# A change to a kernel

A Trainium2 kernel in Tile for eight cores. Each change is traced through the code before it is run; then its result is given, and at the end why.

## The inputs

From the reference program:

~~~python
D_MODEL = 1024
BATCH = 1
SEQ = 256
DEPTH = 2
N_BRANCHES = 4
BRANCH_WIDTH = D_MODEL // N_BRANCHES
MOBA_HEADS = 4
MOBA_HEAD_DIM = BRANCH_WIDTH // MOBA_HEADS
MOBA_BLOCK = 256
MOBA_TOPK = 3
Q_BLOCK = 128
CONV_WIDTH = 3
POOL_WINDOWS = (2, 4, 8, 16)
POOL_GROUP = BRANCH_WIDTH // len(POOL_WINDOWS)
DIFF_HEADS = 4
DIFF_V_DIM = BRANCH_WIDTH // DIFF_HEADS
DIFF_QK_DIM = DIFF_V_DIM // 2
REL_BUCKETS = 32
REL_MAX_DIST = 128
N_ATTN_HEADS = MOBA_HEADS + DIFF_HEADS
N_MIX_SLICES = 10
W_IN_WIDTH = N_MIX_SLICES * BRANCH_WIDTH + N_BRANCHES * D_MODEL
D_FF_DENSE = 2816
N_EXPERTS = 8
TOP_K_EXPERTS = 2
D_FF_EXPERT = 3584
N_DENSE = (DEPTH + 1) // 2
N_MOE = DEPTH // 2
RMS_EPS = 1e-6
SUBLN_EPS = 1e-5
NEG_INF = -1e30
kernel_name = "hybrid_moba_conv_pool_diffattn_moe"
_drawn_inputs = setup_float32
def setup_float32(seed: int = 0) -> dict:
    key = jax.random.key(0)
    ks = jax.random.split(key, 20)
    def nrm(k, shape, scale):
        return jax.random.normal(k, shape, jnp.float32) * scale
    return {
        "x": nrm(ks[0], (BATCH, SEQ, D_MODEL), 1.0),
        "bias_table": nrm(ks[1], (REL_BUCKETS, N_ATTN_HEADS), 0.5),
        "mix_norm_g": 1.0 + nrm(ks[2], (DEPTH, D_MODEL), 0.05),
        "w_in": nrm(ks[3], (DEPTH, D_MODEL, W_IN_WIDTH), D_MODEL ** -0.5),
        "conv_w": nrm(ks[4], (DEPTH, CONV_WIDTH, BRANCH_WIDTH), CONV_WIDTH ** -0.5),
        "pool_w": nrm(ks[5], (DEPTH, len(POOL_WINDOWS), POOL_GROUP, POOL_GROUP), POOL_GROUP ** -0.5),
        "pool_scale": 1.0 + nrm(ks[6], (DEPTH, BRANCH_WIDTH), 0.1),
        "diff_lambda": nrm(ks[7], (DEPTH, 4, DIFF_QK_DIM), 0.1),
        "diff_subln_g": 1.0 + nrm(ks[8], (DEPTH, DIFF_V_DIM), 0.05),
        "branch_proj": nrm(ks[9], (DEPTH, N_BRANCHES, BRANCH_WIDTH, D_MODEL), BRANCH_WIDTH ** -0.5),
        "w_out": nrm(ks[10], (DEPTH, D_MODEL, D_MODEL), D_MODEL ** -0.5),
        "ffn_norm_g": 1.0 + nrm(ks[11], (DEPTH, D_MODEL), 0.05),
        "dense_w1": nrm(ks[12], (N_DENSE, D_MODEL, D_FF_DENSE), D_MODEL ** -0.5),
        "dense_w3": nrm(ks[13], (N_DENSE, D_MODEL, D_FF_DENSE), D_MODEL ** -0.5),
        "dense_w2": nrm(ks[14], (N_DENSE, D_FF_DENSE, D_MODEL), D_FF_DENSE ** -0.5),
        "moe_router": nrm(ks[15], (N_MOE, D_MODEL, N_EXPERTS), D_MODEL ** -0.5),
        "moe_w1": nrm(ks[16], (N_MOE, N_EXPERTS, D_MODEL, D_FF_EXPERT), D_MODEL ** -0.5),
        "moe_w3": nrm(ks[17], (N_MOE, N_EXPERTS, D_MODEL, D_FF_EXPERT), D_MODEL ** -0.5),
        "moe_w2": nrm(ks[18], (N_MOE, N_EXPERTS, D_FF_EXPERT, D_MODEL), D_FF_EXPERT ** -0.5),
        "final_norm_g": 1.0 + nrm(ks[19], (D_MODEL,), 0.05),
    }
def setup_float32(seed=0):
    import zlib
    import numpy as np
    out = dict(_drawn_inputs(seed))
    spreads = {}
    factors = {}
    for name, (base, spread) in spreads.items():
        noise = np.random.default_rng([zlib.crc32(name.encode()), seed]).standard_normal(out[name].shape)
        drawn = base * np.exp(spread * noise) if base else spread * noise
        out[name] = __import__('jax').numpy.asarray(drawn.astype(out[name].dtype))
    for name, factor in factors.items():
        out[name] = (out[name] * factor).astype(out[name].dtype)
    return out
def setup_inputs():
    return {k: jnp.asarray(v).astype(jnp.bfloat16) for k, v in setup_float32(0).items()}
~~~

## The kernel

This version passes the check below. Parts that the changes do not touch are left out, as marked.

~~~python
import math
import numpy as np
import concourse.bass as bass
from concourse import mybir
AX = ("core_a", "core_b", "hbm")
BF = mybir.dt.bfloat16
HF = mybir.dt.float16
F32 = mybir.dt.float32
FR = mybir.dt.float32r
ACT = mybir.ActivationFunctionType
ALU = mybir.AluOpType
X = mybir.AxisListType.X
RG = [list(range(8))]
NT = 256
CAP = 104
EPS = 1e-6
SUBLN_EPS = 1e-5
NEG = -1e30
def input_shard_spec():
    return {
        "bias_table": (None, AX),
        "conv_w": (None, None, AX),
# ... lines 23 to 36 left out
def _bucket(d):
    n = np.maximum(d, 0)
    nf = np.maximum(n, 16).astype(np.float32)
    large = 16 + (np.log(nf / np.float32(16)) / np.float32(math.log(8.0)) * np.float32(16)).astype(np.int32)
    large = np.minimum(large, 31)
    return np.where(n < 16, n, large)
# ... lines 43 to 72 left out
    c128 = np.zeros((128, 3, 128), np.float32)
# ... lines 74 to 76 left out
    c128 = c128.reshape(128, 384)
    iota = np.broadcast_to(np.arange(1, 153, dtype=np.float32), (128, 152)).copy()
    return oh, pm, cst, c128, iota, li
def kernel(tc, ins, outs):
    import ml_dtypes
    nc = tc.nc
    V, S, T, G, SY = nc.vector, nc.scalar, nc.tensor, nc.gpsimd, nc.sync
# ... lines 84 to 92 left out
    KB = 1024
    W0 = 112 * KB
    with tc.sbuf_pool(name="wp", bufs=1) as wp, tc.sbuf_pool(name="cp", bufs=1) as cp, \
# ... lines 96 to 98 left out
        def ps(shape, dtype=F32):
            cnt[0] += 1
            n = 1
            for q in shape[1:]:
                n *= q
            t = pp.tile([128, 2048 // mybir.dt.size(dtype)], dtype, tag="ps", name=f"ps{cnt[0]}")
            v = t[0:shape[0], 0:n]
            if len(shape) == 3:
                v = v.rearrange("p (a b) -> p a b", a=shape[1])
            return v
        def tmp(shape, dtype, tag, pool=None):
            cnt[0] += 1
            return (pool or ap).tile(shape, dtype, tag=tag, name=f"{tag}_{cnt[0]}")
        places = {}
        tops = {"early": 88 * KB, "mix": 88 * KB, "ffn": 88 * KB, "moe": 88 * KB, "setup": 110 * KB}
        def region(phase):
            def alloc(shape, dtype, tag):
                n = mybir.dt.size(dtype)
                for q in shape[1:]:
                    n *= q
                n = (n + 31) // 32 * 32
                key = (phase, tag)
                if key not in places:
                    places[key] = tops[phase]
                    tops[phase] += n
                    assert tops[phase] <= (112 if phase == "setup" else 110) * KB, (phase, tag, tops)
                cnt[0] += 1
                return wp.tile(shape, dtype, name=f"{tag}_{cnt[0]}", offset=places[key])
            return alloc
        early, mix, ffn, moe, setup = (region(p) for p in ("early", "mix", "ffn", "moe", "setup"))
        def after(dma, inst):
            tc.add_manual_dep(dma.ins, inst.ins.name, mybir.DependencyInfo(mybir.DependencyClass.Sync, mybir.DependencyReason.DATA), reason="pace")
        xin = early([128, 2, 1024], BF, "xin")
        xv = ins["x"][0].rearrange("(i p) d -> p i d", p=128)
        for i in range(2):
            SY.dma_start(out=xin[:, i, :], in_=xv[:, i, :])
        c128 = cp.tile([128, 3, 128], BF, name="c128")
        S.dma_start(out=c128[:], in_=c128_d[:, :].rearrange("p (a b) -> p a b", a=3))
        ident, tri, flipm = (c128[:, j, :] for j in range(3))
        prm = early([32, 128], BF, "prm")
        V.memset(prm[:], 0.0)
        S.dma_start(out=prm[0:8, :], in_=ins["mix_norm_g"][0].rearrange("(k p) -> k p", p=128))
        ohs = early([33, 512], BF, "ohs")
        G.dma_start(out=ohs[:], in_=oh_d[:, :])
        tcol = early([33, 1], BF, "tcol")
        V.memset(tcol[32:33, :], NEG)
        G.dma_start(out=tcol[0:32, :], in_=ins["bias_table"][:, :])
        prm2 = setup([32, 128], BF, "prm2")
        V.memset(prm2[:], 0.0)
        G.dma_start(out=prm2[1:3, :], in_=ins["ffn_norm_g"][:, :])
# ... lines 149 to 151 left out
        G.dma_start(out=prm2[12:14, 0:64], in_=ins["diff_subln_g"][:, :])
        dl = setup([128, 2, 4, 32], BF, "dl")
        G.dma_start(out=dl[:], in_=ins["diff_lambda"][:, :, :].rearrange("l a d -> (l a d)").partition_broadcast(128))
        identh = cp.tile([128, 128], HF, name="identh")
        G.tensor_copy(identh[:], ident)
        iota = cp.tile([128, 152], HF, name="iota")
        rt_b = cp.tile([128, 8], BF, name="rt_b")
        onesb = cp.tile([128, 128], BF, name="onesb")
        V.memset(onesb[:], 1.0)
        onesr = cp.tile([128, 128], FR, name="onesr")
        V.tensor_copy(onesr[:], onesb[:])
        mhalf = cp.tile([128, 2], F32, name="mhalf")
        V.memset(mhalf[:], -0.5)
        warm = cp.tile([128, 1], F32, name="warm")
        S.activation(warm[:], mhalf[:, 0:1], ACT.Exp)
        W = {}
        def w_tile(name, shape, off):
            W[name] = wp.tile(shape, BF, name=name, offset=off)
            return W[name]
        gate_on = [None]
        def ld(out, in_):
            d = SY.dma_start(out=out, in_=in_)
            if gate_on[0] is not None:
                after(d, gate_on[0])
        def mix_tiles(l, off):
            for nm, shape, n in (("wqk", [128, 8, 128], 2048), ("wvp", [128, 8, 128], 2048), ("wcv", [128, 8, 96], 1536),
                                 ("wg", [128, 4, 8, 128], 8192), ("pj", [128, 8, 128], 2048), ("wo", [128, 8, 128], 2048), ("pw", [128, 32], 64)):
                w_tile(f"{nm}{l}", shape, off)
                off += n
            return off
        def load_qkv(l, js=range(4)):
            w = ins["w_in"][l].rearrange("(k p) n -> p k n", p=128)
            base = (pid % 4) * 64 + (pid // 4) * 1792
            for j in js:
                if j < 3:
                    ld(W[f"wqk{l}"][:, :, 64 * j:64 * j + 64] if j < 2 else W[f"wvp{l}"][:, :, 0:64], w[:, :, bass.ds(base + 256 * j, 64)])
                else:
                    ld(W[f"wvp{l}"][:, :, 64:128], w[:, :, bass.ds((pid // 2) * 64 + 1536, 64)])
        def load_cv(l):
            w = ins["w_in"][l].rearrange("(k p) n -> p k n", p=128)
            for j in range(3):
                ld(W[f"wcv{l}"][:, :, 32 * j:32 * j + 32], w[:, :, bass.ds(pid * 32 + 768 + 256 * j, 32)])
            ld(W[f"pw{l}"][0:64, :], ins["pool_w"][l, 0])
        def load_g(l, bs):
            w = ins["w_in"][l].rearrange("(k p) n -> p k n", p=128)
            for b in bs:
                ld(W[f"wg{l}"][:, b, :, :], w[:, :, bass.ds(pid * 128 + 2560 + 1024 * b, 128)])
        def load_po(l):
            bp, pj = ins["branch_proj"][l], W[f"pj{l}"]
            for b, p0, h0, nr, nh in ((0, 0, 0, 4, 4), (3, 64, 0, 4, 4), (1, 0, 4, 8, 2), (2, 0, 6, 8, 2)):
                ld(pj[p0:p0 + 16 * nr, h0:h0 + nh, :], bp[b].rearrange("(q h) n -> q h n", h=nh))
            ld(W[f"wo{l}"][:], ins["w_out"][l].rearrange("(p k) n -> p k n", p=128))
        off = mix_tiles(0, W0)
        for nm, shape, n in (("d1", [128, 8, 352], 5632), ("d3", [128, 8, 352], 5632), ("d2", [128, 3, 1024], 6144)):
# ... lines 206 to 208 left out
        cst = cp.tile([128, 16], F32, name="cst")
        xo_b = setup([128, 2, 128], BF, "xo_b")
        PM = wp.tile([128, 2, 256], BF, name="PM", offset=W0 + 55 * KB)
        def first_small():
            SY.dma_start(out=cst[:], in_=cst_d[bass.ds(pid, 1), :, :].rearrange("a p n -> (a p) n"))
            SY.dma_start(out=PM[:], in_=pm_d[bass.ds(pid, 1), :, :].rearrange("a p (i t) -> (a p) i t", i=2))
            SY.dma_start(out=prm2[0:1, :], in_=ins["mix_norm_g"][1:2, bass.ds(pid * 128, 128)])
            SY.dma_start(out=xo_b[:], in_=xv[:, :, bass.ds(pid * 128, 128)])
# ... lines 217 to 222 left out
        SY.dma_start(out=rt_b[:], in_=ins["moe_router"][0])
        def load_d13(nm, src):
            ld(W[nm][:], ins[src][0].rearrange("(k p) n -> p k n", p=128))
        load_d13("d1", "dense_w1")
        ld(W["d2"][0:96, 2, :], ins["dense_w2"][0, 256:352])
        ld(W["d2"][:, 0, :], ins["dense_w2"][0, 0:128])
        mw1, mw3, mw2 = [None] * 7, [None] * 7, [None] * 7
        s1 = ins["moe_w1"][0, 0].rearrange("(k p) n -> p k n", p=128)
        s3 = ins["moe_w3"][0, 0].rearrange("(k p) n -> p k n", p=128)
        s2 = ins["moe_w2"][0, 0].rearrange("(f p) n -> p f n", p=128)
        def piece(which, q, h, p):
            lst, src, o = ((mw1, s1, 0), (mw2, s2, W0), (mw3, s3, 56 * KB))[which - 1]
            if lst[q] is None:
                shape = [128, 4, 1024] if which == 2 else [128, 8, 512]
                lst[q] = wp.tile(shape, BF, name=f"mw{which}_{q}", offset=o + 8 * KB * q)
            if which == 2:
                a, b = (0, 4) if p is None else (2 * p, 2 * p + 2)
                ld(lst[q][:, a:b, 512 * h:512 * h + 512], src[:, 4 * q + a:4 * q + b, 512 * h:512 * h + 512])
            else:
                a, b = (4 * h, 4 * h + 4) if p is None else (4 * h + 2 * p, 4 * h + 2 * p + 2)
                ld(lst[q][:, a:b, :], src[:, a:b, 512 * q:512 * q + 512])
        order = [(w, q, h, p) for q in range(7) for w in (1, 3) for h in range(2) for p in range(2)] + [(2, q, h, p) for h in range(2) for q in range(7) for p in range(2)]
        def moe_next(n):
            n = int(2 * n)
            while n:
                w, q, h, p = order.pop(0)
                if n > 1 and p == 0 and len(order) > 1:
                    order.pop(0)
                    piece(w, q, h, None)
                    n -= 2
                else:
                    piece(w, q, h, p)
                    n -= 1
        def at(inst):
            gate_on[0] = inst
        def load_d2(k):
            ld(W["d2"][:, k, :], ins["dense_w2"][0, 128 * k:128 * k + 128])
        def loads_conv(l):
            if l == 0:
                load_d2(1)
            else:
                moe_next(0.5)
        def loads_A(l):
            if l == 0:
                load_d13("d3", "dense_w3")
            else:
                moe_next(1.5)
        def loads_A2(l):
            if l == 0:
                load_qkv(1, (0,))
            else:
                moe_next(0.5)
        def loads_B(l):
            if l == 0:
                load_cv(1)
                load_qkv(1, (1,))
            else:
                moe_next(2.5)
        def loads_C():
            load_qkv(1, (2, 3))
            load_g(1, (1, 2, 0, 3))
            moe_next(2.5)
        def loads_D():
            load_po(1)
        def warm_pe(src, n):
            pd = ps([128, 256])
            for _ in range(n):
                T.matmul(pd, lhsT=identh[:], rhs=src, start=True, stop=True)
        order_guard = tc.manual_schedule(engines={mybir.EngineType.PE, mybir.EngineType.DVE, mybir.EngineType.Activation})
        order_guard.__enter__()
        ss = cp.tile([128, 2], F32, name="ss0")
        junk = early([128, 1024], BF, "junk")
        for i in range(2):
            S.activation(junk[:], xin[:, i, :], ACT.Square, scale=1.0 / 32, accum_out=ss[:, i:i + 1])
        px = [ps([128, 512], BF).rearrange("p (k t) -> p k t", k=2) for _ in range(4)]
        g0 = cp.tile([128, 8], F32, name="g0")
        for i in range(2):
            for k in range(8):
                T.transpose(px[k // 2][:, k % 2, 128 * i:128 * i + 128], xin[:, i, 128 * k:128 * k + 128], ident)
            if i == 0:
                pt = ps([128, 8], BF)
                T.transpose(pt, prm[0:8, :], ident[0:8, 0:8])
                V.tensor_copy(g0[:], pt)
        rtok = tmp([128, 2], F32, "rtok")
        XG = tmp([128, 8, 256], HF, "gath", gp)
        for k in range(8):
            if k in (2, 4, 7):
                S.activation(XG[:, k, :], px[k // 2][:, k % 2, :], ACT.Copy, scale=g0[:, k:k + 1])
            else:
                V.tensor_scalar(XG[:, k, :], px[k // 2][:, k % 2, :], g0[:, k:k + 1], None, op0=ALU.mult)
            if k == 0:
                V.tensor_scalar(ss[:], ss[:], EPS, None, op0=ALU.add)
                G.tensor_tensor(rtok[:], ss[:], mhalf[:], op=ALU.pow)
        pb = ps([1, 512])
        T.matmul(pb, lhsT=tcol[:], rhs=ohs[:], start=True, stop=True)
        brow = early([1, 512], BF, "brow")
        V.tensor_copy(brow[:], pb)
        BT = wp.tile([128, 2, 256], BF, name="BT", offset=W0 + 54 * KB)
# ... lines 321 to 324 left out
        def bcast(rtok):
            dg = tmp([128, 2, 128], FR, "dg")
            pR = ps([128, 256])
            V.tensor_scalar(dg[:, 0, :], ident, rtok[:, 0:1], None, op0=ALU.mult)
            S.activation(dg[:, 1, :], ident, ACT.Copy, scale=rtok[:, 1:2])
            for i in range(2):
                T.matmul(pR[:, 128 * i:128 * i + 128], lhsT=onesr[:], rhs=dg[:, i, :], start=True, stop=True)
            R = tmp([128, 256], F32, "R")
            S.copy(out=R[:], in_=pR)
            return R
        GM1, GF0, GF1, GFIN, CW, PSC, SLN = 0, 1, 2, 3, 4, 10, 12
        par = cp.tile([128, 32], F32, name="par")
        rt = cp.tile([128, 8], F32, name="rt")
        cdg = cp.tile([128, 2, 3, 32], HF, name="cdg")
        gsub = cp.tile([128, 2], F32, name="gsub")
        ls = cp.tile([128, 4], F32, name="ls")
        le = cp.tile([128, 4], F32, name="le")
        neglam = cp.tile([128, 2], F32, name="neglam")
        lamv = cp.tile([128, 2, 2], F32, name="lamv")
        V.memset(lamv[:], 1.0)
        xT = cp.tile([128, 256], F32, name="xT")
        xgo = cp.tile([128, 256], F32, name="xgo")
        gh = cp.tile([128, 4], F32, name="gh")
        lp = setup([128, 4, 32], F32, "lp")
        G.tensor_tensor(lp[:].rearrange("p (l a) d -> p l a d", l=2), dl[:, :, 0::2, :], dl[:, :, 1::2, :], op=ALU.mult)
        def params():
            pt = ps([128, 32], BF)
            T.transpose(pt, prm2[:], ident[0:32, 0:32])
            V.tensor_copy(par[:], pt)
            V.tensor_reduce(ls[:], lp[:], axis=X, op=ALU.add)
            S.activation(le[:], ls[:], ACT.Exp)
            for l in range(2):
                V.tensor_tensor(neglam[:, l:l + 1], le[:, 2 * l + 1:2 * l + 2], le[:, 2 * l:2 * l + 1], op=ALU.subtract)
                V.tensor_scalar(lamv[:, l, 1:2], neglam[:, l:l + 1], -lam_init[l], cst[:, 2:3], op0=ALU.add, op1=ALU.mult)
            for l in range(2):
                V.tensor_scalar(gsub[:, l:l + 1], par[:, SLN + l:SLN + l + 1], cst[:, 5 + l:6 + l], cst[:, 7:8], op0=ALU.mult, op1=ALU.add)
            for j in range(6):
                G.tensor_scalar(cdg[64:96, j // 3, j % 3, :], identh[64:96, 64:96], par[64:96, CW + j:CW + j + 1], None, op0=ALU.mult)
        def params2():
            V.tensor_scalar(gh[:], par[:, 0:4], 0.5, None, op0=ALU.mult)
            px = ps([128, 256], BF)
            for i in range(2):
                T.transpose(px[:, 128 * i:128 * i + 128], xo_b[:, i, :], ident)
            S.copy(out=xT[:], in_=px)
            G.tensor_scalar(xgo[:], xT[:], par[:, GF0:GF0 + 1], None, op0=ALU.mult)
            G.tensor_copy(rt[:], rt_b[:])
        def gather(src, pat="R p f -> S p R f", **kw):
            dst = tmp([128, 8, 256], HF, "gath", gp)
            how = "rearrange" if "p S f" in pat.split("->")[0] else "repeat"
            with tc.collective(replica_groups=RG, shared_outs=[dst[:]], sems=1) as cc:
                inc = cc.remote_dma_broadcast_einops(dst[:], src, remote_sem=cc.sems[0], **{how: pat}, **kw)
                cc.wait_inc(cc.sems[0], inc, acquire=[dst[:]])
            return dst
        def residual(psrc):
            V.scalar_tensor_tensor(xT[:], in0=psrc, scalar=0.5, in1=xT[:], op0=ALU.mult, op1=ALU.add)
        def scaled(out, psrc, gcol):
            return V.scalar_tensor_tensor(out, in0=psrc, scalar=gh[:, gcol:gcol + 1], in1=xgo[:], op0=ALU.mult, op1=ALU.add)
        def prescale(gcol):
            V.tensor_scalar(xgo[:], xT[:], par[:, gcol:gcol + 1], None, op0=ALU.mult)
        def norm_hop(psrc, gcol, gnext):
# ... lines 385 to 402 left out
            with tc.collective(replica_groups=RG, shared_outs=[xgT[:], rows[:]], sems=2) as cc:
                i1 = cc.remote_dma_broadcast_einops(xgT[:], xg[:], remote_sem=cc.sems[0], repeat="R p f -> S p R f")
                i2 = cc.remote_dma_broadcast_einops(rows[:], row[:], remote_sem=cc.sems[1], repeat="R p f -> S p R f")
                cc.wait_inc(cc.sems[0], i1, acquire=[xgT[:]])
                cc.wait_inc(cc.sems[1], i2, acquire=[rows[:]])
            prescale(gnext)
            rsum = tmp([128, 2], F32, "rsum")
# ... lines 410 to 413 left out
        def mixer(l, XG, R, rtok):
# ... lines 415 to 420 left out
            for k in range(8):
                if k == 4 * l:
                    R = bcast(rtok)
                T.matmul(pc, lhsT=wcv[:, k, :], rhs=XG[:, k, :], start=k == 0, stop=k == 7)
            Q = mix([64, 2, 256], HF, "Q")
            K = mix([64, 256], HF, "K")
# ... lines 427 to 438 left out
            E = [mix([128, 2, 128], HF, "E0"), mix([128, 2, 256], HF, "E1")]
# ... lines 440 to 456 left out
            def fill(n):
                for _ in range(min(n, len(todo))):
                    g, b, k = todo.pop(0)
                    if g == 1 and len(pg) == 1:
                        pg.append(ps([128, 2, 256]))
                    T.matmul(pg[g][:, b, :], lhsT=wg[:, ((1, 2), (0, 3))[g][b], k, :], rhs=XG[:, k, :], start=k == 0, stop=k == 7)
            def gate_act(g):
                z = mix([128, 2, 256], F32, f"z{g}")
                for b in range(2):
                    V.tensor_tensor(z[:, b, :], pg[g][:, b, :], R[:], op=ALU.mult)
                S.activation(th[:, 2 * g:2 * g + 2, :], z[:], ACT.Tanh, scale=0.5)
# ... lines 468 to 471 left out
            AT = [mix([128, 128], HF, "AT0"), mix([128, 2, 128], HF, "AT1")]
            VP = mix([128, 2, 128], HF, "VP")
# ... lines 474 to 512 left out
            py = ps([128, 256])
            T.matmul(py[96:128], lhsT=pw[0:64, :], rhs=plb[:], start=True, stop=True, tile_position=(0, 96))
            S.activation(mine[96:128, :], py[96:128], ACT.Copy, scale=par[96:128, PSC + l:PSC + l + 1])
            fill(8)
            dn = mix([128, 2, 128], HF, "dn")
            pn = ps([64, 256])
            for i in range(2):
                V.tensor_scalar(dn[:, i, :], identh[:], rr[:, i:i + 1], None, op0=ALU.mult)
                T.matmul(pn[:, 128 * i:128 * i + 128], lhsT=on[:, i, :], rhs=dn[:, i, :], start=True, stop=True)
            gA = V.tensor_scalar(mine[0:64, :], pn, gsub[0:64, l:l + 1], None, op0=ALU.mult)
            at(gA)
            loads_A(l)
            Y = tmp([128, 8, 256], HF, "gath", gp)
            parts = ((64, 96, 4, 6, 2), (96, 128, 6, 8, 2), (0, 64, 0, 4, 4))
            with tc.collective(replica_groups=RG, shared_outs=[Y[:]], sems=3) as cc:
                incs = [cc.remote_dma_broadcast_einops(Y[:, h0:h1, :], mine[p0:p1, :], remote_sem=sem, repeat="R (p h) f -> S (R p) h f", sizes={"h": nh})
                        for sem, (p0, p1, h0, h1, nh) in zip(cc.sems, parts)]
                for sem, inc, (_, _, h0, h1, _) in zip(cc.sems, incs, parts):
                    cc.wait_inc(sem, inc, acquire=[Y[:, h0:h1, :]])
            fill(32)
            gate_act(0)
# ... lines 534 to 538 left out
            def proj(b, slot, p0, p1, hs):
                for h in hs:
                    T.matmul(pps[slot], lhsT=pj[p0:p1, h, :], rhs=Y[p0:p1, h, :], start=h == hs[0], stop=h == hs[-1], tile_position=(p0, 0))
            mm = mix([128, 4, 256], HF, "mm")
            m2 = mix([128, 3, 256], HF, "m2")
            def weigh(a, b, src):
                return V.scalar_tensor_tensor(mm[:, a:b, :] if b > a + 1 else mm[:, a, :], in0=th[:, a:b, :] if b > a + 1 else th[:, a, :], scalar=1.0, in1=src, op0=ALU.add, op1=ALU.mult)
            proj(1, 0, 0, 128, (4, 5))
            proj(2, 1, 0, 128, (6, 7))
            at(weigh(0, 2, pcp))
            loads_A2(l)
            V.tensor_tensor(m2[:, 0, :], mm[:, 0, :], mm[:, 1, :], op=ALU.add)
            proj(0, 2, 0, 64, range(4))
            proj(3, 3, 64, 128, range(4))
            weigh(2, 3, pps[2])
            V.tensor_tensor(m2[:, 1, :], m2[:, 0, :], mm[:, 2, :], op=ALU.add)
            weigh(3, 4, pps[3])
            mg = tmp([128, 256], HF, "mg")
            gB = V.tensor_tensor(mg[:], m2[:, 1, :], mm[:, 3, :], op=ALU.add)
            at(gB)
            loads_B(l)
            warm_pe(XG[:, 0, :], 18)
            MG = gather(mg[:], pat="R (p h) f -> S (R p) h f", sizes={"h": 8})
            pw_ = ps([128, 256])
            for k in range(8):
                T.matmul(pw_, lhsT=wo[:, k, :], rhs=MG[:, k, :], start=k == 0, stop=k == 7)
            return pw_
        def reduce_hop(snd):
            RV = gather(snd[:], pat="R p S f -> S p R f")
            pr = ps([128, 256])
            for k in range(8):
                T.matmul(pr, lhsT=identh[:], rhs=RV[:, k, :], start=k == 0, stop=k == 7)
            return pr
        XG, rtok = norm_hop(mixer(0, XG, None, rtok), GF0, GM1)
        gT = ffn([128, 3, 256], HF, "gT")
        R = None
        for j in range(3):
            M = 128 if j < 2 else 96
            pa = ps([128, 2, 256])
            for w, d in enumerate(("d1", "d3")):
                for k in range(8):
                    if j == 0 and w == 1 and k == 4:
                        R = bcast(rtok)
                    T.matmul(pa[0:M, w, :], lhsT=W[d][:, k, 128 * j:128 * j + M], rhs=XG[:, k, :], start=k == 0, stop=k == 7)
            z = ffn([128, 2, 256], F32, f"z{j}")
            t = ffn([128, 256], F32, f"tf{j}")
            V.tensor_tensor(z[0:M, 0, :], pa[0:M, 0, :], R[0:M, :], op=ALU.mult)
            S.activation(t[0:M, :], z[0:M, 0, :], ACT.Tanh, scale=0.5)
            V.tensor_tensor(z[0:M, 1, :], pa[0:M, 1, :], R[0:M, :], op=ALU.mult)
            V.scalar_tensor_tensor(t[0:M, :], in0=t[0:M, :], scalar=1.0, in1=z[0:M, 0, :], op0=ALU.add, op1=ALU.mult)
            V.tensor_tensor(gT[0:M, j, :], t[0:M, :], z[0:M, 1, :], op=ALU.mult)
        snd = tmp([128, 8, 256], HF, "gath", gp)
        parts = [ps([128, 256]) for _ in range(6)]
        def w2mm(m, js):
            for j in js:
                M = 128 if j < 2 else 96
                T.matmul(parts[m], lhsT=W["d2"][0:M, j, 128 * m:128 * m + 128], rhs=gT[0:M, j, :], start=j == 0, stop=j == 2)
        for m in range(6):
            w2mm(m, (0, 1))
        for m in range(8):
# ... lines 599 to 601 left out
            w2mm(m, (2,) if m < 6 else range(3))
            ev = V.tensor_copy(snd[:, m, :], parts[m]) if m % 2 else S.copy(out=snd[:, m, :], in_=parts[m])
            if m == 2:
                at(ev)
                moe_next(0.5)
        at(ev)
        loads_D()
        warm_pe(XG[:, 0, :], 15)
        XG, rtok = norm_hop(reduce_hop(snd), GM1, GF1)
        pr = mixer(1, XG, None, rtok)
        xg = moe([128, 256], F32, "xgf")
        residual(pr)
        at(scaled(xg[:], pr, GF1))
        moe_next(0.5)
        sqf = moe([128, 256], BF, "sqf")
        S.activation(sqf[:], xT[:], ACT.Square, scale=1.0 / 32)
        xgb = tmp([128, 256], HF, "xg")
        V.tensor_copy(xgb[:], xg[:])
        pt = ps([128, 256], HF)
        pl = ps([128, 2, 16])
        for i in range(2):
            T.matmul(pl[:, i, 0:8], lhsT=xg[:, 128 * i:128 * i + 128], rhs=rt[:], start=True, stop=True)
            T.matmul(pl[:, i, 8:9], lhsT=sqf[:, 128 * i:128 * i + 128], rhs=onesb[:, 0:1], start=True, stop=True)
        for i in range(2):
            T.transpose(pt[:, 128 * i:128 * i + 128], xgb[:, 128 * i:128 * i + 128], identh[:])
        lg = tmp([128, 2, 9], F32, "lg")
        V.tensor_copy(lg[:], pl[:, :, 0:9])
        prescale(GFIN)
        tm = tmp([128, 256], HF, "xg")
        at(S.copy(out=tm[:], in_=pt))
        moe_next(len(order) / 2)
        XT = tmp([128, 8, 256], HF, "gath", gp)
        LG = cp.tile([128, 8, 18], F32, name="LG")
        with tc.collective(replica_groups=RG, shared_outs=[XT[:], LG[:]], sems=2) as cc:
            i2 = cc.remote_dma_broadcast_einops(LG[:], lg[:].rearrange("p a b -> p (a b)"), remote_sem=cc.sems[1], repeat="R p f -> S p R f")
            i1 = cc.remote_dma_broadcast_einops(XT[:], tm[:], remote_sem=cc.sems[0], repeat="R p f -> S p R f")
            cc.wait_inc(cc.sems[1], i2, acquire=[LG[:]])
            cc.wait_inc(cc.sems[0], i1, acquire=[XT[:]])
        lgs = cp.tile([128, 2, 9], F32, name="lgs")
        V.tensor_reduce(lgs[:].rearrange("p a b -> p (a b)"), LG[:].rearrange("p r f -> p f r"), axis=X, op=ALU.add)
        rm = cp.tile([128, 2], F32, name="rm")
        V.tensor_scalar(rm[:], lgs[:, :, 8], EPS, None, op0=ALU.add)
        G.tensor_tensor(rm[:], rm[:], mhalf[:], op=ALU.pow)
        m8 = cp.tile([128, 2, 8], F32, name="m8")
        ix = cp.tile([128, 2, 8], mybir.dt.uint32, name="ix")
        for i in range(2):
            V.max(out=m8[:, i, :], in_=lgs[:, i, 0:8])
        for i in range(2):
            V.max_index(out=ix[:, i, :], in_max=m8[:, i, :], in_values=lgs[:, i, 0:8])
        eq = cp.tile([128, 2, 2], F32, name="eq")
        V.tensor_scalar(eq[:], ix[:, :, 0:2], cst[:, 4:5], None, op0=ALU.is_equal)
        eqb = cp.tile([128, 2, 2], BF, name="eqb")
        V.tensor_copy(eqb[:], eq[:])
        mask = cp.tile([128, 2], F32, name="mask")
        V.tensor_reduce(mask[:], eq[:], axis=X, op=ALU.add)
        ppos = ps([128, 4])
        for o, ws in enumerate(((tri, None), (onesb[:], tri), (onesb[:], onesb[:]))):
            mms = [(w, i, j) for i, w in enumerate(ws) if w is not None for j in range(2)]
            for q, (w, i, j) in enumerate(mms):
                T.matmul(ppos[:, o:o + 1], lhsT=w, rhs=eqb[:, i, j:j + 1], start=q == 0, stop=q == len(mms) - 1)
        pos = cp.tile([128, 2], F32, name="pos")
        V.tensor_tensor(pos[:], ppos[:, 0:2], mask[:], op=ALU.mult)
        ntok = cp.tile([1, 1], mybir.dt.int32, name="ntok")
        def sel_tile(c0, n, scal, tag):
            t = tmp([128, 2, n], HF, tag)
            p = pos
            if c0:
                p = tmp([128, 2], F32, tag + "p")
                V.tensor_scalar(p[:], pos[:], -float(c0), None, op0=ALU.add)
            for i in range(2):
                V.tensor_scalar(t[:, i, :], iota[:, 0:n], p[:, i:i + 1], scal[:, i:i + 1], op0=ALU.is_equal, op1=ALU.mult)
            return t
        sel0 = sel_tile(0, CAP, rm, "sel")
        V.tensor_copy(ntok[:], ppos[0:1, 2:3])
        dd = cp.tile([128, 2], F32, name="dd")
        V.tensor_tensor(dd[:], m8[:, :, 1], m8[:, :, 0], op=ALU.subtract)
        V.tensor_tensor(dd[:], dd[:], rm[:], op=ALU.mult)
        ee = cp.tile([128, 2], F32, name="ee")
        S.activation(ee[:], dd[:], ACT.Exp)
        w12 = cp.tile([128, 2, 2], F32, name="w12")
        V.tensor_scalar(w12[:, :, 0], ee[:], 1.0, None, op0=ALU.add)
        V.reciprocal(w12[:, :, 0], w12[:, :, 0])
        V.tensor_tensor(w12[:, :, 1], w12[:, :, 0], ee[:], op=ALU.mult)
        V.tensor_tensor(eq[:], eq[:], w12[:], op=ALU.mult)
        gate = cp.tile([128, 2], F32, name="gate")
        V.tensor_reduce(gate[:], eq[:], axis=X, op=ALU.add)
        def expert_pass(c0, C, sel):
            nf = 512 // C
            HG = mo.tile([128, 8, C], HF, name=f"HG{c0}", offset=8512)
            for h in range(0, 8, nf):
                kk = min(nf, 8 - h)
                ph = ps([128, nf, C])
                for k in range(kk):
                    for i in range(2):
                        T.matmul(ph[:, k, :], lhsT=XT[:, h + k, 128 * i:128 * i + 128], rhs=sel[:, i, :], start=i == 0, stop=i == 1)
                if (h // nf) % 2:
                    V.tensor_copy(HG[:, h:h + kk, :], ph[:, 0:kk, :])
                else:
                    S.copy(out=HG[:, h:h + kk, :], in_=ph[:, 0:kk, :])
            chunks = [(a, min(128, C - a)) for a in range(0, C, 128)]
            selT = []
            def make_selT():
                selg = sel_tile(c0, C, gate, f"selg{c0}")
                for a, n in chunks:
                    pst = ps([128, 256], HF)
                    for i in range(2):
                        T.transpose(pst[0:n, 128 * i:128 * i + 128], selg[:, i, a:a + n], identh[:])
                    t = tmp([128, 256], HF, f"selT{c0}_{a}")
                    S.copy(out=t[0:n, :], in_=pst[0:n, :])
                    selT.append(t)
            def combine(n, Ys):
                for m in range(4 * n, 4 * n + 4):
                    po = ps([128, 256])
                    for ci, (a, M) in enumerate(chunks):
                        T.matmul(po, lhsT=Ys[ci][0:M, 128 * m:128 * m + 128], rhs=selT[ci][0:M, :], start=ci == 0, stop=ci == len(chunks) - 1)
                    d = snd[:, m, :]
                    if c0:
                        V.tensor_tensor(d, po, d, op=ALU.add)
                    elif m % 2:
                        S.copy(out=d, in_=po)
                    else:
                        V.tensor_copy(d, po)
            GT = mo.tile([128, 28, C], HF, name=f"GT{c0}", offset=0)
            groups = [(f, min(nf, 28 - f)) for f in range(0, 28, nf)]
            for gi, (f0, n) in enumerate(groups):
                p1, p3 = ps([128, nf, C]), ps([128, nf, C])
                for p, w in ((p1, mw1), (p3, mw3)):
                    for j in range(n):
                        q, fo = divmod(f0 + j, 4)
                        for k in range(8):
                            T.matmul(p[:, j, :], lhsT=w[q][:, k, 128 * fo:128 * fo + 128], rhs=HG[:, k, :], start=k == 0, stop=k == 7)
                t = mo.tile([128, nf, C], HF, name=f"mt{c0}_{gi}", offset=10944)
                S.activation(t[:, 0:n, :], p1[:, 0:n, :], ACT.Tanh, scale=0.5)
                V.scalar_tensor_tensor(t[:, 0:n, :], in0=t[:, 0:n, :], scalar=1.0, in1=p1[:, 0:n, :], op0=ALU.add, op1=ALU.mult)
                V.tensor_tensor(GT[:, f0:f0 + n, :], t[:, 0:n, :], p3[:, 0:n, :], op=ALU.mult)
                if gi == 1:
                    make_selT()
            Ys = []
            for ci, (a, M) in enumerate(chunks):
                Ysb = mo.tile([128, 1024], HF, name=f"Ysb{c0}_{ci}", offset=8512) if ci == 0 else tmp([24, 1024], HF, "Ysb1")
                for n in range(2):
                    py = ps([128, 512])
                    for f in range(28):
                        T.matmul(py[0:M, :], lhsT=GT[:, f, a:a + M], rhs=mw2[f // 4][:, f % 4, 512 * n:512 * n + 512], start=f == 0, stop=f == 27)
                    o = 512 * n
                    for e in (0, 256):
                        S.copy(out=Ysb[0:M, o + e:o + e + 256], in_=py[0:M, e:e + 256])
                    if len(chunks) == 1:
                        combine(n, [Ysb])
                Ys.append(Ysb)
            if len(chunks) > 1:
                for n in range(2):
                    combine(n, Ys)
        snd = tmp([128, 8, 256], HF, "gath", gp)
        expert_pass(0, CAP, sel0)
        nreg = nc.values_load(ntok[0:1, 0:1], min_val=0, max_val=256)
        with tc.If(nreg > CAP):
            expert_pass(CAP, 256 - CAP, sel_tile(CAP, 256 - CAP, rm, "selo"))
        RV = gather(snd[:], pat="R p S f -> S p R f")
        V.tensor_tensor(RV[:, 0:4, :], RV[:, 0:4, :], RV[:, 4:8, :], op=ALU.add)
        V.tensor_tensor(RV[:, 0:2, :], RV[:, 0:2, :], RV[:, 2:4, :], op=ALU.add)
        V.tensor_tensor(RV[:, 0, :], RV[:, 0, :], RV[:, 1, :], op=ALU.add)
        pr = RV[:, 0, :]
        xgb = tmp([128, 256], HF, "xg")
        residual(pr)
        for i in range(2):
            c = slice(128 * i, 128 * i + 128)
            V.scalar_tensor_tensor(xgb[:, c], in0=RV[:, 0, c], scalar=gh[:, GFIN:GFIN + 1], in1=xgo[:, c], op0=ALU.mult, op1=ALU.add)
        sqf = tmp([128, 256], BF, "sq")
        S.activation(sqf[:], xT[:], ACT.Square, scale=1.0 / 32)
        pt = ps([128, 256], HF)
        pl = ps([128, 2])
        for i in range(2):
            T.transpose(pt[:, 128 * i:128 * i + 128], xgb[:, 128 * i:128 * i + 128], identh[:])
        for i in range(2):
            T.matmul(pl[:, i:i + 1], lhsT=sqf[:, 128 * i:128 * i + 128], rhs=onesb[:, 0:1], start=True, stop=True)
        tm = tmp([128, 256], HF, "xg")
        S.copy(out=tm[:], in_=pt)
        lg = tmp([128, 2], F32, "lgf")
        V.tensor_scalar(lg[:], pl, EPS / 8, None, op0=ALU.add)
        XT2 = tmp([128, 8, 256], HF, "gath", gp)
        LG2 = cp.tile([128, 8, 2], F32, name="LG2")
        with tc.collective(replica_groups=RG, shared_outs=[XT2[:], LG2[:]], sems=2) as cc:
            i2 = cc.remote_dma_broadcast_einops(LG2[:], lg[:], remote_sem=cc.sems[1], repeat="R p f -> S p R f")
            i1 = cc.remote_dma_broadcast_einops(XT2[:], tm[:], remote_sem=cc.sems[0], repeat="R p f -> S p R f")
            cc.wait_inc(cc.sems[1], i2, acquire=[LG2[:]])
            cc.wait_inc(cc.sems[0], i1, acquire=[XT2[:]])
        l2 = cp.tile([128, 2], F32, name="l2")
        V.tensor_reduce(l2[:], LG2[:].rearrange("p r f -> p f r"), axis=X, op=ALU.add)
        rf = cp.tile([128, 2], F32, name="rf")
        G.tensor_tensor(rf[:], l2[:], mhalf[:], op=ALU.pow)
        fin = mo.tile([128, 2, 8, 128], BF, name="fin", offset=0)
        x2v = XT2[:].rearrange("p r (i d) -> p i r d", i=2)
        for i in range(2):
            for h in range(2):
                V.tensor_scalar(fin[:, i, 4 * h:4 * h + 4], x2v[:, i, 4 * h:4 * h + 4], rf[:, i:i + 1], None, op0=ALU.mult)
                (SY if h else S).dma_start(out=out[0, 128 * i:128 * i + 128, 512 * h:512 * h + 512], in_=fin[:, i, 4 * h:4 * h + 4].rearrange("p r d -> p (r d)"))
        order_guard.__exit__(None, None, None)
~~~

## The check

Each version is built for the chip and then run in the instruction-level simulator with its race detector on. The run must end, and the outputs must be finite and agree with the reference within bounds. A version can fail by a data race, a semaphore race, a deadlock, NaN or inf, wrong values, a read of memory that it has not written, or a refusal by the build. The simulator fills memory that was never written with NaN and refuses most reads of bytes that still belong to an earlier tile. Tile gives a tile its slot at its first write; tiles of one tag take their slots in the order in which the code first writes them, while other ready work may be reordered; a deadlock over slots is found when the kernel is built.

## Change 1, to the kernel above

~~~diff
--- before.py
+++ after.py
@@ -236,12 +236,13 @@
                 shape = [128, 4, 1024] if which == 2 else [128, 8, 512]
                 lst[q] = wp.tile(shape, BF, name=f"mw{which}_{q}", offset=o + 8 * KB * q)
             if which == 2:
+                c, n = ((0, 512), (512, 256), (768, 256))[h]
                 a, b = (0, 4) if p is None else (2 * p, 2 * p + 2)
-                ld(lst[q][:, a:b, 512 * h:512 * h + 512], src[:, 4 * q + a:4 * q + b, 512 * h:512 * h + 512])
+                ld(lst[q][:, a:b, c:c + n], src[:, 4 * q + a:4 * q + b, c:c + n])
             else:
                 a, b = (4 * h, 4 * h + 4) if p is None else (4 * h + 2 * p, 4 * h + 2 * p + 2)
                 ld(lst[q][:, a:b, :], src[:, a:b, 512 * q:512 * q + 512])
-        order = [(w, q, h, p) for q in range(7) for w in (1, 3) for h in range(2) for p in range(2)] + [(2, q, h, p) for h in range(2) for q in range(7) for p in range(2)]
+        order = [(w, q, h, p) for q in range(7) for w in (1, 3) for h in range(2) for p in range(2)] + [(2, q, h, p) for h in range(3) for q in range(7) for p in range(2)]
         def moe_next(n):
             n = int(2 * n)
             while n:
@@ -624,6 +625,7 @@
             T.matmul(pl[:, i, 8:9], lhsT=sqf[:, 128 * i:128 * i + 128], rhs=onesb[:, 0:1], start=True, stop=True)
         for i in range(2):
             T.transpose(pt[:, 128 * i:128 * i + 128], xgb[:, 128 * i:128 * i + 128], identh[:])
+        warm_pe(XG[:, 0, :], 9)
         lg = tmp([128, 2, 9], F32, "lg")
         V.tensor_copy(lg[:], pl[:, :, 0:9])
         prescale(GFIN)
@@ -637,6 +639,8 @@
             i1 = cc.remote_dma_broadcast_einops(XT[:], tm[:], remote_sem=cc.sems[0], repeat="R p f -> S p R f")
             cc.wait_inc(cc.sems[1], i2, acquire=[LG[:]])
             cc.wait_inc(cc.sems[0], i1, acquire=[XT[:]])
+        def split(t):
+            return t[:].rearrange("p a b -> p (a b)").rearrange("p (i s f) -> p i s f", i=2, s=8)
         lgs = cp.tile([128, 2, 9], F32, name="lgs")
         V.tensor_reduce(lgs[:].rearrange("p a b -> p (a b)"), LG[:].rearrange("p r f -> p f r"), axis=X, op=ALU.add)
         rm = cp.tile([128, 2], F32, name="rm")
@@ -659,6 +663,7 @@
             mms = [(w, i, j) for i, w in enumerate(ws) if w is not None for j in range(2)]
             for q, (w, i, j) in enumerate(mms):
                 T.matmul(ppos[:, o:o + 1], lhsT=w, rhs=eqb[:, i, j:j + 1], start=q == 0, stop=q == len(mms) - 1)
+        warm_pe(xgb[:], 4)
         pos = cp.tile([128, 2], F32, name="pos")
         V.tensor_tensor(pos[:], ppos[:, 0:2], mask[:], op=ALU.mult)
         ntok = cp.tile([1, 1], mybir.dt.int32, name="ntok")
@@ -700,8 +705,8 @@
                     S.copy(out=HG[:, h:h + kk, :], in_=ph[:, 0:kk, :])
             chunks = [(a, min(128, C - a)) for a in range(0, C, 128)]
             selT = []
+            selg = sel_tile(c0, C, gate, f"selg{c0}")
             def make_selT():
-                selg = sel_tile(c0, C, gate, f"selg{c0}")
                 for a, n in chunks:
                     pst = ps([128, 256], HF)
                     for i in range(2):
@@ -709,12 +714,13 @@
                     t = tmp([128, 256], HF, f"selT{c0}_{a}")
                     S.copy(out=t[0:n, :], in_=pst[0:n, :])
                     selT.append(t)
-            def combine(n, Ys):
-                for m in range(4 * n, 4 * n + 4):
+            def combine(m0, n, Ys):
+                for m in range(m0, m0 + n):
                     po = ps([128, 256])
                     for ci, (a, M) in enumerate(chunks):
                         T.matmul(po, lhsT=Ys[ci][0:M, 128 * m:128 * m + 128], rhs=selT[ci][0:M, :], start=ci == 0, stop=ci == len(chunks) - 1)
-                    d = snd[:, m, :]
+                    d = snd[:, :, m, :]
+                    po = po.rearrange("p (i f) -> p i f", i=2)
                     if c0:
                         V.tensor_tensor(d, po, d, op=ALU.add)
                     elif m % 2:
@@ -730,70 +736,73 @@
                         q, fo = divmod(f0 + j, 4)
                         for k in range(8):
                             T.matmul(p[:, j, :], lhsT=w[q][:, k, 128 * fo:128 * fo + 128], rhs=HG[:, k, :], start=k == 0, stop=k == 7)
+                if gi == 0:
+                    make_selT()
                 t = mo.tile([128, nf, C], HF, name=f"mt{c0}_{gi}", offset=10944)
                 S.activation(t[:, 0:n, :], p1[:, 0:n, :], ACT.Tanh, scale=0.5)
                 V.scalar_tensor_tensor(t[:, 0:n, :], in0=t[:, 0:n, :], scalar=1.0, in1=p1[:, 0:n, :], op0=ALU.add, op1=ALU.mult)
                 V.tensor_tensor(GT[:, f0:f0 + n, :], t[:, 0:n, :], p3[:, 0:n, :], op=ALU.mult)
-                if gi == 1:
-                    make_selT()
             Ys = []
             for ci, (a, M) in enumerate(chunks):
                 Ysb = mo.tile([128, 1024], HF, name=f"Ysb{c0}_{ci}", offset=8512) if ci == 0 else tmp([24, 1024], HF, "Ysb1")
-                for n in range(2):
-                    py = ps([128, 512])
+                for o, n in ((0, 2), (512, 1), (768, 1)):
+                    py = [ps([128, 256]) for _ in range(n)]
                     for f in range(28):
-                        T.matmul(py[0:M, :], lhsT=GT[:, f, a:a + M], rhs=mw2[f // 4][:, f % 4, 512 * n:512 * n + 512], start=f == 0, stop=f == 27)
-                    o = 512 * n
-                    for e in (0, 256):
-                        S.copy(out=Ysb[0:M, o + e:o + e + 256], in_=py[0:M, e:e + 256])
+                        for e in range(n):
+                            T.matmul(py[e][0:M, :], lhsT=GT[:, f, a:a + M], rhs=mw2[f // 4][:, f % 4, o + 256 * e:o + 256 * e + 256], start=f == 0, stop=f == 27)
+                    for e in range(n):
+                        d = o + 256 * e
+                        S.copy(out=Ysb[0:M, d:d + 128], in_=py[e][0:M, 0:128])
+                        S.copy(out=Ysb[0:M, d + 128:d + 256], in_=py[e][0:M, 128:256])
                     if len(chunks) == 1:
-                        combine(n, [Ysb])
+                        combine(o // 128, 2 * n, [Ysb])
                 Ys.append(Ysb)
             if len(chunks) > 1:
-                for n in range(2):
-                    combine(n, Ys)
-        snd = tmp([128, 8, 256], HF, "gath", gp)
+                combine(0, 8, Ys)
+        snd = split(tmp([128, 8, 256], HF, "gath", gp))
         expert_pass(0, CAP, sel0)
         nreg = nc.values_load(ntok[0:1, 0:1], min_val=0, max_val=256)
         with tc.If(nreg > CAP):
             expert_pass(CAP, 256 - CAP, sel_tile(CAP, 256 - CAP, rm, "selo"))
-        RV = gather(snd[:], pat="R p S f -> S p R f")
-        V.tensor_tensor(RV[:, 0:4, :], RV[:, 0:4, :], RV[:, 4:8, :], op=ALU.add)
-        V.tensor_tensor(RV[:, 0:2, :], RV[:, 0:2, :], RV[:, 2:4, :], op=ALU.add)
-        V.tensor_tensor(RV[:, 0, :], RV[:, 0, :], RV[:, 1, :], op=ALU.add)
-        pr = RV[:, 0, :]
+        RV = split(tmp([128, 8, 256], HF, "gath", gp))
+        with tc.collective(replica_groups=RG, shared_outs=[RV], sems=2) as cc:
+            incs = [cc.remote_dma_broadcast_einops(RV[:, i], snd[:, i], remote_sem=cc.sems[i], rearrange="R p S f -> S p R f") for i in range(2)]
+            for i in range(2):
+                cc.wait_inc(cc.sems[i], incs[i], acquire=[RV[:, i]])
         xgb = tmp([128, 256], HF, "xg")
-        residual(pr)
+        sqf = tmp([128, 256], BF, "sq")
+        tm = tmp([128, 256], HF, "mg")
+        pt = [ps([128, 128], HF) for _ in range(2)]
+        pl = ps([128, 2])
         for i in range(2):
             c = slice(128 * i, 128 * i + 128)
-            V.scalar_tensor_tensor(xgb[:, c], in0=RV[:, 0, c], scalar=gh[:, GFIN:GFIN + 1], in1=xgo[:, c], op0=ALU.mult, op1=ALU.add)
-        sqf = tmp([128, 256], BF, "sq")
-        S.activation(sqf[:], xT[:], ACT.Square, scale=1.0 / 32)
-        pt = ps([128, 256], HF)
-        pl = ps([128, 2])
-        for i in range(2):
-            T.transpose(pt[:, 128 * i:128 * i + 128], xgb[:, 128 * i:128 * i + 128], identh[:])
-        for i in range(2):
-            T.matmul(pl[:, i:i + 1], lhsT=sqf[:, 128 * i:128 * i + 128], rhs=onesb[:, 0:1], start=True, stop=True)
-        tm = tmp([128, 256], HF, "xg")
-        S.copy(out=tm[:], in_=pt)
+            V.tensor_tensor(RV[:, i, 0:4], RV[:, i, 0:4], RV[:, i, 4:8], op=ALU.add)
+            V.tensor_tensor(RV[:, i, 0:2], RV[:, i, 0:2], RV[:, i, 2:4], op=ALU.add)
+            V.tensor_tensor(RV[:, i, 0], RV[:, i, 0], RV[:, i, 1], op=ALU.add)
+            V.scalar_tensor_tensor(xgb[:, c], in0=RV[:, i, 0], scalar=gh[:, GFIN:GFIN + 1], in1=xgo[:, c], op0=ALU.mult, op1=ALU.add)
+            V.scalar_tensor_tensor(xT[:, c], in0=RV[:, i, 0], scalar=0.5, in1=xT[:, c], op0=ALU.mult, op1=ALU.add)
+            T.transpose(pt[i], xgb[:, c], identh[:])
+            S.activation(sqf[:, c], xT[:, c], ACT.Square, scale=1.0 / 32)
+            S.copy(out=tm[:, c], in_=pt[i])
+            T.matmul(pl[:, i:i + 1], lhsT=sqf[:, c], rhs=onesb[:, 0:1], start=True, stop=True)
         lg = tmp([128, 2], F32, "lgf")
         V.tensor_scalar(lg[:], pl, EPS / 8, None, op0=ALU.add)
-        XT2 = tmp([128, 8, 256], HF, "gath", gp)
+        XT2 = split(tmp([128, 8, 256], HF, "gath", gp))
         LG2 = cp.tile([128, 8, 2], F32, name="LG2")
-        with tc.collective(replica_groups=RG, shared_outs=[XT2[:], LG2[:]], sems=2) as cc:
-            i2 = cc.remote_dma_broadcast_einops(LG2[:], lg[:], remote_sem=cc.sems[1], repeat="R p f -> S p R f")
-            i1 = cc.remote_dma_broadcast_einops(XT2[:], tm[:], remote_sem=cc.sems[0], repeat="R p f -> S p R f")
-            cc.wait_inc(cc.sems[1], i2, acquire=[LG2[:]])
-            cc.wait_inc(cc.sems[0], i1, acquire=[XT2[:]])
+        with tc.collective(replica_groups=RG, shared_outs=[XT2, LG2[:]], sems=3) as cc:
+            i0 = cc.remote_dma_broadcast_einops(XT2[:, 0], tm[:, 0:128], remote_sem=cc.sems[0], repeat="R p f -> S p R f")
+            i2 = cc.remote_dma_broadcast_einops(LG2[:], lg[:], remote_sem=cc.sems[2], repeat="R p f -> S p R f")
+            i1 = cc.remote_dma_broadcast_einops(XT2[:, 1], tm[:, 128:256], remote_sem=cc.sems[1], repeat="R p f -> S p R f")
+            cc.wait_inc(cc.sems[2], i2, acquire=[LG2[:]])
+            cc.wait_inc(cc.sems[0], i0, acquire=[XT2[:, 0]])
+            cc.wait_inc(cc.sems[1], i1, acquire=[XT2[:, 1]])
         l2 = cp.tile([128, 2], F32, name="l2")
         V.tensor_reduce(l2[:], LG2[:].rearrange("p r f -> p f r"), axis=X, op=ALU.add)
         rf = cp.tile([128, 2], F32, name="rf")
         G.tensor_tensor(rf[:], l2[:], mhalf[:], op=ALU.pow)
         fin = mo.tile([128, 2, 8, 128], BF, name="fin", offset=0)
-        x2v = XT2[:].rearrange("p r (i d) -> p i r d", i=2)
         for i in range(2):
             for h in range(2):
-                V.tensor_scalar(fin[:, i, 4 * h:4 * h + 4], x2v[:, i, 4 * h:4 * h + 4], rf[:, i:i + 1], None, op0=ALU.mult)
+                V.tensor_scalar(fin[:, i, 4 * h:4 * h + 4], XT2[:, i, 4 * h:4 * h + 4], rf[:, i:i + 1], None, op0=ALU.mult)
                 (SY if h else S).dma_start(out=out[0, 128 * i:128 * i + 128, 512 * h:512 * h + 512], in_=fin[:, i, 4 * h:4 * h + 4].rearrange("p r d -> p (r d)"))
         order_guard.__exit__(None, None, None)
~~~

### Trace

1. The diff, hunk by hunk.
 - `piece` and `order`: column pieces of `mw2` become 512, 256 and 256 wide, with h in range(3).
 - `warm_pe(XG[:, 0, :], 9)` follows the router transposes. It takes one "ps" bank and reads a "gath" tile.
 - `split` is a view of [128,8,256] as [128,2,8,128].
 - `warm_pe(xgb[:], 4)` follows `ppos`. It takes one "ps" bank and reads an "xg" tile.
 - `selg` is made before the groups, and `make_selT` runs at gi == 0.
 - `combine(m0, n, Ys)` writes `snd[:, :, m, :]`.
 - `py` becomes a list of [128,256] banks.
 - The last reduce and the last gather are cut into token halves, with 2 and 3 semaphores. `tm` moves from tag "xg" to tag "mg".

2. Pieces of `mw2`. h=0 gives columns 0–511, h=1 gives 512–767 and h=2 gives 768–1023. The entries number 56 + 3·7·2 = 98. `order` gives h=2 only to `which == 2`, so h=2 never reaches `mw1` or `mw3`. The drain is `moe_next(len(order) / 2)`, so n equals len(order). If an odd p=1 entry is first, it costs one; every later pair costs two. n reaches 0 with the list empty, and every column of `mw2` is loaded before the experts.

3. Matmuls of the second expert product. The trips are (0,2), (512,1), (768,1). In the first, e=0 reads columns 0–255 into `py[0]` and e=1 reads 256–511 into `py[1]`. Could the interleaved starts clear each other's bits? Each `ps` call is a 2048-byte tile, one bank, and the Trainium skill's PSUM page limits the clear of a first matmul to the bank it writes. `combine(o // 128, 2 * n)` gives m = 0..3, then 4..5, then 6..7, and the copies have filled exactly those columns of `Ysb`. In the two-chunk pass, `combine(0, 8, Ys)` covers all eight.

4. `selg` for C = 104 needs `gate`, whose `V.tensor_reduce` stands before `expert_pass`. At gi == 0 the PE order is p1, p3, transposes; ACT copies `pst` and then does the tanh. Three banks beside each other give no cycle. For C = 152, nf = 3 and the chunks are 128 and 24; the same order holds inside the `If`.

5. Layout of `snd`. `split` puts token 128·i + f of slice m at [p, i, m, f]; `po` is viewed as "p (i f)", [128,2,128], matching `d`. `RV[:, i]` and `snd[:, i]` are both [128,8,128] under "R p S f -> S p R f". Each half has its own semaphore and `acquire`. In-place adds go 4, 2, 1 slices over identical start addresses, so no shifted overlap arises.

6. Tail. For i=0, V writes `xgb[:, 0:128]` and `xT`, PE transposes into `pt[0]`, ACT squares and then copies, and PE writes `pl` column 0. i=1 repeats this with `pt[1]`. First writes to "ps" go `pt[0]`, `pl`, `pt[1]`; three banks at most. The start in `pl` column 1 clears bits and not the data of column 0. `XT2[:, i, 4h:4h+4]` is [128,4,128], equal to the `fin` slice.

7. New readers of old tiles: which slot does `xgb` hold at `warm_pe(xgb[:], 4)`? The printed order is `xgb = tmp([128, 256], HF, "xg")`, then `tm = tmp([128, 256], HF, "xg")` written by `S.copy(out=tm[:], in_=pt)`, then the collective that sends `tm`, then `LG`, `lgs`, `ix`, `eq`, `eqb`, the `ppos` matmuls, and only then the new read. Before the change, the last reader of `xgb` was the transposes into `pt`, ahead of `tm`. Now both tiles of one tag are alive across the collective.

8. With one slot for "xg", `tm` waits for the release of `xgb`, which waits for the four warm matmuls. PE order is fixed by `tc.manual_schedule`, so those follow the `ppos` matmuls. These need `eqb`, hence `LG` from the collective. ACT also follows its fixed order, stuck on the copy into `tm`, and the copies of `HG` stand behind it; the PE reads before the warm matmuls need only `LG`.

9. Does step 8 close a cycle by itself? The `LG` transfer needs `lg`, not `tm`, but the collective issues `i2` and `i1` together under one `shared_outs` and waits for both. If the block is one unit, the cycle is `tm` → `xgb` release → `ppos` → `LG` → collective → `tm`. If not, `LG` could come through alone. The printed lines favour the unit reading without proving it.

10. How many slots does "xg" have? The pool lines (96–98) are left out, so only space can speak. `wp` ends at 112 KB + 7·8 KB = 172032 bytes. `mo` ends at 10944 + 912 = 11856. Printed `cp` tiles sum to about 6.9 KB. The SBUF page of the Trainium skill gives about 208 KiB usable, 212992 bytes, so some 22 KB remain for "gath" and `ap`. Two "gath" slots take 8192. Printed `ap` tags (`dg` 1024, `R` 1024, `Ysb1` 2048, `selT` three times 512, four `sel` tiles about 2050, `xg`, `mg`, `sq` 512 each) reach about 9 KB at one slot and 18 KB at two. 8 + 18 exceeds 22, so one slot per `ap` tag is the likely value, though the `cp` total is partly unseen. The tail agrees: there `tm` and `xgb` now interleave, and `tm` was moved to "mg", a move needed only if "xg" holds one tile.

11. `warm_pe(XG[:, 0, :], 9)` asks the same of "gath". `Y` and then `MG` are taken after `XG`, and the old last reader of `XG` came before `MG`. Now `XG`, `Y` and `MG` overlap in order: with two slots `MG` could take `Y`'s slot once `proj` has read it, if the allocator hands out whichever is free; three slots are surely enough. This one stays open but milder. `XT` needs a slot only after these nine matmuls, which do not depend on it.

12. Weighing. The data layout, PSUM banks, piece ranges and semaphores hold on every schedule traced. The riskiest new access is `warm_pe(xgb[:], 4)`, which keeps the "xg" slot past the tile that must take it next. The space sum points to one slot, making a cycle found when the kernel is built. The hidden slot count leaves a real chance of a pass; the forecast is a deadlock.

Verdict before the run: it deadlocks (chance of passing: 40 in 100).

### Result

The version deadlocked.

~~~text
concourse.bass_interp.DeadlockException: Deadlock detected!
Tile xg_178_1065 (needed by I-1066, InstTensorCopy from kernel.py::633) is waiting for a slot of tag 'xg' of pool 'ap' (bufs=1); all of that tag's slots are held by xg_173_1042.
If the tiles on a line above must be live at the same time, raise bufs= for their tag or give some of them another tag.
Core 0, ins I-1067, InstDMACopy from kernel.py::173 deadlocked waiting for instruction I-1066, InstTensorCopy from kernel.py::633 to complete in instruction I-1067
Core 0, ins I-1069, InstDMACopy from kernel.py::173 deadlocked waiting for instruction I-1066, InstTensorCopy from kernel.py::633 to complete in instruction I-1069
Core 0, ins I-1081, InstDMACopy from kernel.py::173 deadlocked waiting for
~~~

## Trying a fix

Step 8 found this cycle: the message confirms bufs=1 for "xg" in pool `ap`. Line 633, `S.copy(out=tm[:], in_=pt)`, is I-1066 writing xg_178_1065; xg_173_1042 is `xgb`, held by `warm_pe(xgb[:], 4)`. Reading `tm` there keeps the warm matmuls and frees `xgb`. The message's end is cut.

~~~diff
--- before.py
+++ after.py
@@ -664,5 +664,5 @@
             for q, (w, i, j) in enumerate(mms):
                 T.matmul(ppos[:, o:o + 1], lhsT=w, rhs=eqb[:, i, j:j + 1], start=q == 0, stop=q == len(mms) - 1)
-        warm_pe(xgb[:], 4)
+        warm_pe(tm[:], 4)
         pos = cp.tile([128, 2], F32, name="pos")
         V.tensor_tensor(pos[:], ppos[:, 0:2], mask[:], op=ALU.mult)
~~~

`xgb` now ends at its transposes, which need nothing from the collective, so `tm` gets the slot. `tm` has the same shape and dtype, is written before the send, and may be read beside it. The next "xg" write is in the tail, after the four matmuls. No tile or bank is added. The remaining risk is a second fault, hidden until now, in the token halves or their semaphores. Chance of passing: 86 in 100.

The patched version passed the check.

The run confirms the cure for the check; the patched version was not run on a chip. All four warm matmuls stay, and `xgb` is free before `tm` is written. The try's "Step 8 found this cycle" goes too far: that step gives the chain, but not the edge that closes it. The passing run leaves `warm_pe(XG[:, 0, :], 9)` in place, so it needs no mending for the check.

## Why change 1 failed

The deciding rule comes from the message and the statement on slots: with one slot, a tag's old tile must have its last reader before the next tile's first write, or a last reader that does not wait for that write, through data or through a fixed order. The transposes into `pt`, ahead of the copy, met it before the change.

The closing edge is not printed. Order within each of PE, DVE and Activation alone would not close it through the printed data, since `LG` needs `lg` and not `tm`.

On a chip. The build stops while the instructions are being ordered, so no program exists and nothing reaches a chip.

The trace in hindsight. The forecast was right. Step 7 decided it, and step 10 inferred one slot although the pool lines are left out; the message confirms it.

Step 9 is loose in saying that the collective "waits for both": at run time `cc.wait_inc` executes nothing by default, and a reader of `LG` waits only for the count of `LG`; this does not speak for the order in which the build schedules the block, where the deadlock was found. The closing edge of the cycle was a guess.

Step 10's `cp` total, "about 6.9 KB", recounts to 6368 bytes with tiles rounded to 32 bytes; the remainder is still near 22 KB, so its conclusion stands.

Step 11's doubt over "gath" is settled for the check by the patched version, which keeps the nine matmuls on `XG` and passes. The hidden slot count of "gath" stays unknown.

To carry over. When an added filler matmul reads an old pool tile, find the next tile of that tag that needs its slot. Check that the new read does not wait for that tile's first write, through data or through a fixed order, or that the tag has a slot for each tile alive at once.
